# A change to a kernel

A Trainium2 kernel in Tile. Each change is traced through the code before it is run; then its result is given, and at the end why.

## The inputs

From the reference program:

~~~python
D_MODEL = 1024
BATCH = 1
SEQ = 512
DEPTH = 1
HEAD_DIM = 64
MIX_WIDTH = D_MODEL
FOX_WIDTH = MIX_WIDTH // 2
SB_WIDTH = MIX_WIDTH - FOX_WIDTH
N_FOX_HEADS = FOX_WIDTH // HEAD_DIM
N_SB_HEADS = SB_WIDTH // HEAD_DIM
IN_PROJ_WIDTH = 3 * FOX_WIDTH + 3 * SB_WIDTH + N_FOX_HEADS
Q_BLOCK = 128
N_MEM = 256
N_XATTN_HEADS = 4
XATTN_HEAD_DIM = D_MODEL // N_XATTN_HEADS
N_GROUPS = 4
EXPERTS_PER_GROUP = 4
N_EXPERTS = N_GROUPS * EXPERTS_PER_GROUP
TOP_K_IN_GROUP = 2
D_FF_EXPERT = D_MODEL // 4
EPS = 1e-6
kernel_name = "hymba_fox_stickbreak_hmoe_layer"
_drawn_inputs = setup_inputs
def setup_inputs(seed: int = 0) -> dict:
    key = jax.random.key(seed)
    ks = jax.random.split(key, 24)
    f32 = jnp.float32
    nrm = lambda k, shape, scale: jax.random.normal(k, shape, f32) * scale
    gain = lambda k, shape: 1.0 + 0.02 * jax.random.normal(k, shape, f32)
    L = DEPTH
    return {
        "x": jax.random.normal(ks[0], (BATCH, SEQ, D_MODEL), f32),
        "mem": jax.random.normal(ks[1], (BATCH, N_MEM, D_MODEL), f32),
        "norm_mix": gain(ks[2], (L, D_MODEL)),
        "w_in": nrm(ks[3], (L, D_MODEL, IN_PROJ_WIDTH), D_MODEL ** -0.5),
        "b_forget": 3.0 + 0.5 * jax.random.normal(ks[4], (L, N_FOX_HEADS), f32),
        "norm_fox_out": gain(ks[5], (L, FOX_WIDTH)),
        "norm_sb_out": gain(ks[6], (L, SB_WIDTH)),
        "w_out": nrm(ks[7], (L, MIX_WIDTH, D_MODEL), MIX_WIDTH ** -0.5),
        "norm_xattn": gain(ks[8], (L, D_MODEL)),
        "norm_mem": gain(ks[9], (L, D_MODEL)),
        "w_xq": nrm(ks[10], (L, D_MODEL, D_MODEL), D_MODEL ** -0.5),
        "w_xkv": nrm(ks[11], (L, D_MODEL, 2 * D_MODEL), D_MODEL ** -0.5),
        "w_xo": nrm(ks[12], (L, D_MODEL, D_MODEL), D_MODEL ** -0.5),
        "norm_ffn": gain(ks[13], (L, D_MODEL)),
        "w_router_group": nrm(ks[14], (L, D_MODEL, N_GROUPS), D_MODEL ** -0.5),
        "b_router_group": nrm(ks[15], (L, N_GROUPS), 0.01),
        "w_router_expert": nrm(ks[16], (L, D_MODEL, N_EXPERTS), D_MODEL ** -0.5),
        "b_router_expert": nrm(ks[17], (L, N_EXPERTS), 0.01),
        "w_exp_gate": nrm(ks[18], (L, N_EXPERTS, D_MODEL, D_FF_EXPERT), D_MODEL ** -0.5),
        "w_exp_up": nrm(ks[19], (L, N_EXPERTS, D_MODEL, D_FF_EXPERT), D_MODEL ** -0.5),
        "w_exp_down": nrm(ks[20], (L, N_EXPERTS, D_FF_EXPERT, D_MODEL), D_FF_EXPERT ** -0.5),
        "norm_final": gain(ks[21], (D_MODEL,)),
    }
def setup_inputs(seed=0):
    import zlib
    import numpy as np
    out = dict(_drawn_inputs(seed))
    spreads = {}
    factors = {'norm_fox_out': 3.122,
     'norm_sb_out': 3.081,
     'norm_xattn': 8.0,
     'norm_mem': 8.0,
     'norm_ffn': 2.87,
     'b_router_group': 64.0,
     'b_router_expert': 6.866,
     'norm_final': 7.56}
    for name, (base, spread) in spreads.items():
        noise = np.random.default_rng([zlib.crc32(name.encode()), seed]).standard_normal(out[name].shape)
        drawn = base * np.exp(spread * noise) if base else spread * noise
        out[name] = __import__('jax').numpy.asarray(drawn.astype(out[name].dtype))
    for name, factor in factors.items():
        out[name] = (out[name] * factor).astype(out[name].dtype)
    return out
~~~

## The kernel

This version passes the check below. Parts that the changes do not touch are left out, as marked.

~~~python
import itertools
from contextlib import ExitStack
import numpy as np
import concourse.bass as bass
import concourse.tile as tile
from concourse import mybir
from concourse.bass import ds
from concourse.masks import make_identity
F32 = mybir.dt.float32
F32R = mybir.dt.float32r
BF = mybir.dt.bfloat16
I32 = mybir.dt.int32
AF = mybir.ActivationFunctionType
OP = mybir.AluOpType
AX = mybir.AxisListType
PSUM = bass.MemoryType.PSUM
DRAM = bass.MemoryType.DRAM
S = 512
D = 1024
NT = 4
KT = 8
M = 256
HD = 64
NH = 8
XH = 4
NE = 16
FF = 256
CAP = 128
EPS = 1e-6
NEG = -1e30
LATE = NE - 2
def layer(ctx, tc, a, out, dbg=None):
# ... lines 33 to 41 left out
    def pool(c, name, bufs=1, space=None, side=None):
        kw = dict(name=name, bufs=bufs, reuse_waits="tile")
        if space is not None:
            kw["space"] = space
        if side is not None:
            kw["side"] = side
        return c.enter_context(tc.tile_pool(**kw))
# ... lines 49 to 53 left out
    W = {}
    def ring(**kinds):
        for kind, ps in kinds.items():
            W[kind] = itertools.cycle([(p, n) for p, n in ps for _ in range(n)])
    def wtile(kind, shape, dt):
        p, n = next(W[kind])
        return p.tile([128] + shape, dt, name=kind, bufs=n)
    def wload(src, shape):
        raw = wtile("w", shape, F32)
        o = 0
        for s in src:
            n = s.shape[-1]
            nc.sync.dma_start(raw[:, :, o:o + n], s)
            o += n
        return raw
    def wsplit(raw, shape):
        h = wtile("wh", shape, F32R)
        l = wtile("wl", shape, F32R)
        nc.scalar.copy(h, raw)
        nc.vector.tensor_sub(l, raw, h)
        return h, l
    def wget(src, shape):
        return wsplit(wload([src], shape), shape)
    def kmaj(w, cols):
        return w[:, cols].rearrange("(k p) c -> p k c", p=128)
    def rstd_of(ss, width):
        v = small.tile([128, 1], F32, name="rv")
        y = small.tile([128, 1], F32, name="ry")
        t = small.tile([128, 1], F32, name="rt")
        r = small.tile([128, 1], F32, name="rr")
        nc.scalar.activation(y, ss, AF.Ln, bias=eps, scale=1.0 / width)
        nc.scalar.activation(y, y, AF.Exp, scale=-0.5)
        nc.vector.tensor_scalar(v, ss, -0.5 / width, -0.5 * EPS, op0=OP.mult, op1=OP.add)
        nc.vector.scalar_tensor_tensor(t, y, y, v, op0=OP.mult, op1=OP.mult)
        nc.vector.scalar_tensor_tensor(r, t, 1.5, y, op0=OP.add, op1=OP.mult)
        return r
    def rms(wk, src, gain, dst, width):
        junk = wk.tile([128, D], BF, name="junk", bufs=1)
        ss = small.tile([128, 1], F32, name="ss")
        nc.scalar.activation(junk[:, :width], src, AF.Square, accum_out=ss)
        r = rstd_of(ss, width)
        nc.vector.scalar_tensor_tensor(dst, src, r, gain, op0=OP.mult, op1=OP.mult)
    def gain_bc(p, vec, width, bufs):
        g = p.tile([128, width], F32, name="gain", bufs=bufs)
        nc.gpsimd.dma_start(g, vec.partition_broadcast(128))
        return g
    def to_fm(ps, src, dh, dl, off, nk=8, k0=0):
        for half in range(nk // 4):
            pt = next(ps) if hasattr(ps, "__next__") else ps.tile([128, 4, 128], F32, name="tr")
            for j in range(4):
                k = half * 4 + j
                nc.tensor.transpose(pt[:, j, :], src[:, k * 128:(k + 1) * 128], ident)
            sl = (slice(None), slice(k0 + half * 4, k0 + half * 4 + 4), slice(off, off + 128))
            last = (nc.scalar.copy(dh[sl], pt), nc.vector.tensor_sub(dl[sl], pt, dh[sl]))
        return last
    def mm3(o, lhs, rhs, start, stop):
        (lh, ll), (rh, rl) = lhs, rhs
        nc.tensor.matmul(o, lh, rh, start=start, stop=False)
        nc.tensor.matmul(o, lh, rl, start=False, stop=False)
        nc.tensor.matmul(o, ll, rh, start=False, stop=stop)
    nc.scalar.preload_act_table_set("natural_log_exp_and_others")
    ident = consts.tile([128, 128], F32, name="ident")
    make_identity(nc, ident)
    eps = consts.tile([128, 1], F32, name="eps")
    nc.vector.memset(eps, EPS)
    identb = consts.tile([128, 128], BF, name="identb")
    nc.vector.tensor_copy(identb, ident)
    def affine(t, pattern, op, fill, base, cm):
        nc.gpsimd.affine_select(out=t, in_=t, pattern=pattern, compare_op=op,
                                fill=fill, base=base, channel_multiplier=cm)
    mark("ph1const")
    HO = hop.tile([128, NT, D], F32, name="HO")
# ... lines 126 to 130 left out
    negc = pc.tile([128, 128], BF, name="negc")
    nc.gpsimd.memset(negc, 0.0)
    affine(negc, [[1, 128]], OP.is_ge, NEG, 0, -1)
    negs = pc.tile([128, 128], BF, name="negs")
    nc.gpsimd.memset(negs, 0.0)
    affine(negs, [[1, 128]], OP.is_gt, NEG, 0, -1)
    tuneg = pc.tile([128, 512], F32, name="tuneg")
    nc.gpsimd.memset(tuneg, -1.0)
    affine(tuneg[:, 384:], [[-1, 128]], OP.is_ge, 0.0, 0, 1)
    one2 = pc.tile([2, S], F32, name="one2")
    nc.gpsimd.memset(one2, 1.0)
    vp = pool(c1, "vp", side="right")
    V = vp.tile([128, NT, D], F32, name="V")
    ps1 = ExitStack()
    pj = pool(ps1, "pj", bufs=2, space=PSUM)
    trp = pool(ps1, "trp", bufs=1, space=PSUM)
    zp = pool(ps1, "zp", bufs=1, space=PSUM)
    lgp = pool(ps1, "lgp", bufs=1, space=PSUM)
# ... lines 149 to 151 left out
    mh = mp.tile([128, KT, M], F32R, name="mh")
    ml = mp.tile([128, KT, M], F32R, name="ml")
    cu = ExitStack()
    up = pool(cu, "up", side="left")
    uh = up.tile([128, KT, S], F32R, name="uh")
    ul = up.tile([128, KT, S], F32R, name="ul")
    def three():
        while True:
            for p, n in ((trp, "tr"), (lgp, "lg"), (op_, "o4")):
                yield p.tile([128, 4, 128], F32, name=n)
    mark("norm")
    crow = pc.tile([64, S], F32R, name="crow")
    def forget(ff):
        fe = nw.tile([128, NT, 8], F32, name="fe", bufs=1)
# ... lines 166 to 168 left out
        lf = nw.tile([128, NT, 64], F32, name="lf", bufs=1)
# ... lines 170 to 172 left out
        cps = zp.tile([64, S], F32, name="Z", bufs=3)
# ... lines 174 to 176 left out
        ctmp = nw.tile([64, S], F32R, name="ctmp", bufs=1)
# ... lines 178 to 180 left out
    def v_load(g, c, only=None):
        lo = g * 1536 + 1024 + c * 256
        extra = g == 0 and c == 0
        raws = []
        for kh in (range(2) if only is None else (only,)):
            rows = w_in[kh * 512:(kh + 1) * 512, :].rearrange("(k p) c -> p k c", p=128)
            srcs = [rows[:, :, lo:lo + 256]] + ([rows[:, :, 3072:3080]] if extra else [])
            raws.append(wload(srcs, [4, 264 if extra else 256]))
        return raws
    def v_split(raws):
        return [wsplit(raw, list(raw.shape[1:])) for raw in raws]
    def v_tile(g, c, ws, t, ff=None):
        n = 264 if ff else 256
        tl = slice(t * 128, (t + 1) * 128)
        vps = pj.tile([128, n], F32, name="pj")
        for k in range(KT):
            h, l = ws[k // 4]
            mm3(vps, (uh[:, k, tl], ul[:, k, tl]), (h[:, k % 4, :], l[:, k % 4, :]),
                k == 0, k == KT - 1)
        nc.scalar.copy(V[:, t, g * 512 + c * 256:g * 512 + c * 256 + 256], vps[:, 0:256])
        if ff:
            nc.vector.tensor_add(ff[0][:, t, :], vps[:, 256:264], ff[1])
    def v_proj(g, c):
        extra = g == 0 and c == 0
        raws = v_load(g, c)
        with ExitStack() as after:
            for r in (done if extra else ()):
                after.enter_context(tc.issue_after(r.ins))
            ws = v_split(raws)
        if extra:
            bf = nw.tile([128, 8], F32, name="bf", bufs=1)
            nc.gpsimd.dma_start(bf, a["b_forget"][0].partition_broadcast(128))
            ff = nw.tile([128, NT, 8], F32, name="ff", bufs=1)
        for t in range(NT):
            v_tile(g, c, ws, t, (ff, bf) if extra else None)
        if extra:
            forget(ff)
    def qk_proj(g, p):
        res = []
        for which in range(2):
            lo = g * 1536 + which * 512 + p * 128
            h, l = wget(kmaj(w_in, slice(lo, lo + 128)), [KT, 128])
            ps = pj.tile([128, S], F32, name="pj")
            for k in range(KT):
                mm3(ps, (h[:, k, :], l[:, k, :]), (uh[:, k, :], ul[:, k, :]), k == 0, k == KT - 1)
            th = qk.tile([128, S], F32R, name="th", bufs=2)
            tl = qk.tile([128, S], F32R, name="tl", bufs=2)
            if which == 0:
                nc.scalar.activation(th, ps, AF.Copy, scale=0.125)
                nc.vector.scalar_tensor_tensor(tl, ps, 0.125, th, op0=OP.mult, op1=OP.subtract)
            else:
                nc.scalar.copy(th, ps)
                nc.vector.tensor_sub(tl, ps, th)
# ... lines 234 to 236 left out
        for hh in range(2):
            P = slice(hh * 64, hh * 64 + 64)
            QQ = qk.tile([128, S], F32R, name="QQ", bufs=6)
            KH = qk.tile([128, S], F32R, name="KH", bufs=6)
            parts = [(QQ, 0, qh[P, :]), (QQ, 64, ql[P, :]), (KH, 0, kh[P, :]), (KH, 64, kh[P, :])]
            if g:
                KL = qk.tile([128, S], F32R, name="KL", bufs=3)
                parts += [(KL, 0, kl[P, :]), (KL, 64, kl[P, :])]
                heads.append(((QQ, QQ), (KH, KL)))
            else:
                h = 2 * p + hh
                QX = qk.tile([66, S], F32R, name="QX", bufs=3)
                KX = qk.tile([66, S], F32R, name="KX", bufs=3)
# ... lines 250 to 252 left out
            for dst, o, src in parts:
                n = src.shape[0]
                src = src if src.dtype == F32 else src.bitcast(F32)
                nc.sync.dma_start(dst[o:o + n, :].bitcast(F32), src)
        return heads
    def av(o, i, pT, vcol):
        for s in range(i, NT):
            nc.tensor.matmul(o, pT[:, s - i, :], V[:, s, vcol:vcol + HD], start=s == i, stop=s == NT - 1)
    def transposed(p, w, copy):
        pt = trp.tile([128, NT, 128], F32, name="tr")
        for s in range(w // 128):
            nc.tensor.transpose(pt[:, s, :], p[:, s * 128:(s + 1) * 128], ident)
        pT = wk.tile([128, NT, 128], F32, name="pT", bufs=3)
        copy(pT[:, :w // 128, :], pt[:, :w // 128, :])
        return pT
    def fox_head(h, ops):
        Q, K = ops
        for i in range(NT):
# ... lines 271 to 273 left out
            lg = lgp.tile([128, S], F32, name="lg")
# ... lines 275 to 277 left out
            nm = small.tile([128, 1], F32, name="nm")
            nc.vector.reduce_max(nm, lg[:, :w], axis=AX.X, negate=True)
            p = wk.tile([128, S], F32, name="p", bufs=2)
            sm = small.tile([128, 1], F32, name="sm")
            nc.scalar.activation(p[:, :w], lg[:, :w], AF.Exp, bias=nm, scale=1.0, accum_out=sm)
            rs = small.tile([128, 1], F32, name="rs")
            nc.vector.reciprocal(rs, sm)
            pT = transposed(p, w, nc.vector.tensor_copy)
            o4 = op_.tile([128, HD], F32, name="o4")
            av(o4, i, pT, h * HD)
            nc.scalar.activation(HO[:, i, h * HD:(h + 1) * HD], o4, AF.Copy, scale=rs)
    def exp(o, src):
        nc.scalar.activation(o, src, AF.Exp)
    def sb_head(h, ops):
        Q, K = ops
        o4 = op_.tile([128, NT, HD], F32, name="o4")
        for blocks in ((0,), (1, 3), (2,)):
            z = zp.tile([128, 512], F32, name="Z", bufs=3)
# ... lines 296 to 305 left out
            e = wk.tile([128, 512], F32, name="sa", bufs=6)
# ... lines 307 to 310 left out
            c = wk.tile([128, 512], F32, name="sa", bufs=6)
# ... lines 312 to 325 left out
    g_mix = nw.tile([128, D], F32, name="gain", bufs=2)
# ... lines 327 to 332 left out
    for t in range(NT):
        if t:
            rms(nw, xts[t], g_mix, xts[t], D)
        else:
            junk = nw.tile([128, D], BF, name="junk", bufs=1)
            sh = small.tile([128, 2], F32, name="ssf")
            ss = small.tile([128, 1], F32, name="ss")
# ... lines 340 to 360 left out
    g_mem = nw.tile([128, D], F32, name="gain", bufs=2)
    nc.sync.dma_start(g_mem, a["norm_mem"][0].partition_broadcast(128))
    for t in range(2):
        xt = nw.tile([128, D], F32, name="mt", bufs=2)
# ... lines 365 to 389 left out
    kh_ = kmp.tile([128, KT, M], F32R, name="kmh")
    kl_ = kmp.tile([128, KT, M], F32R, name="kml")
    vm = kmp.tile([128, 2, D], F32, name="vm")
    for j2 in range(4):
        kps = pj.tile([128, 2, M], F32, name="pj")
# ... lines 395 to 403 left out
    def xv_weights(c):
        lo = D + c * 256
        return [wget(w_xkv[kh * 512:(kh + 1) * 512, lo:lo + 256].rearrange("(k p) c -> p k c", p=128), [4, 256])
                for kh in range(2)]
    def xv_proj(c, ws, ps, nm):
        vps = ps.tile([128, 2, 256], F32, name=nm)
        for t in range(2):
            tl = slice(t * 128, (t + 1) * 128)
            for k in range(KT):
                h, l = ws[k // 4]
                mm3(vps[:, t, :], (mh[:, k, tl], ml[:, k, tl]),
                    (h[:, k % 4, :], l[:, k % 4, :]), k == 0, k == KT - 1)
        nc.scalar.copy(vm[:, :, c * 256:(c + 1) * 256], vps)
# ... lines 417 to 422 left out
    pj = pool(ps2, "pj2", bufs=2, space=PSUM)
    trp = pool(ps2, "trp2", bufs=2, space=PSUM)
    lgp = pool(ps2, "lgp2", bufs=2, space=PSUM)
    wp2 = pool(cw, "wp2", side="right")
# ... lines 427 to 431 left out
    def fm_pair(p):
        return (p.tile([128, KT, S], F32R, name="fmh", bufs=1),
                p.tile([128, KT, S], F32R, name="fml", bufs=1))
    def token_major_proj(lhs, w, finish, then, ahead=None):
        lh, ll = lhs
        def unit(nh, kc):
            cs = slice(nh * 512, nh * 512 + 512)
            return wget(w[kc * 256:(kc + 1) * 256, cs].rearrange("(k p) c -> p k c", p=128), [2, 512])
        def mms(ps, t, kc, hl):
            h, l = hl
            tl = slice(t * 128, (t + 1) * 128)
            for kk in range(2):
                k = kc * 2 + kk
                mm3(ps, (lh[:, k, tl], ll[:, k, tl]), (h[:, kk, :], l[:, kk, :]), k == 0, k == KT - 1)
        pss = [pj.tile([128, 512], F32, name="pj" + "ab"[t % 2]) for t in range(NT)]
# ... lines 447 to 455 left out
        for t in range(NT):
            ps = pj.tile([128, 512], F32, name="pja")
# ... lines 458 to 463 left out
    g_mx = nw.tile([128, D], F32, name="gain", bufs=1)
    nc.gpsimd.dma_start(g_mx[:, 0:512], a["norm_fox_out"][0].partition_broadcast(128))
    nc.gpsimd.dma_start(g_mx[:, 512:1024], a["norm_sb_out"][0].partition_broadcast(128))
    for t in range(NT):
        u = fma.tile([128, D], F32, name="u", bufs=2)
        rms(nw, HO[:, t, 0:512], g_mx[:, 0:512], u[:, 0:512], 512)
        rms(nw, HO[:, t, 512:1024], g_mx[:, 512:1024], u[:, 512:1024], 512)
        to_fm(trp, u, mx[0], mx[1], t * 128)
    xv_proj(1, ws, lgp, "lg")
    def add_x(t, cs, ps):
        xr = fma.tile([128, 512], F32, name="xr", bufs=2)
        nc.sync.dma_start(xr, x2[t * 128:(t + 1) * 128, cs])
        nc.vector.tensor_add(HO[:, t, cs], ps, xr)
    ux = fm_pair(fmb)
    g_xa = gain_bc(nw, a["norm_xattn"][0], D, 1)
    def norm_xattn(t):
        u = fma.tile([128, D], F32, name="u", bufs=2)
        rms(nw, HO[:, t, :], g_xa, u, D)
        to_fm(trp, u, ux[0], ux[1], t * 128)
    mark("outproj")
    token_major_proj(mx, w_out, add_x, norm_xattn)
# ... lines 485 to 490 left out
    def look(h2, t):
        tl = slice(t * 128, (t + 1) * 128)
        lg = lgp.tile([128, 2, M], F32, name="lg")
# ... lines 494 to 498 left out
        nm = small.tile([128, 2], F32, name="nm2")
        nc.vector.reduce_max(nm, lg, axis=AX.X, negate=True)
        p = fma.tile([128, 2, M], F32, name="xp", bufs=2)
        sm = small.tile([128, 2], F32, name="sm2")
# ... lines 503 to 505 left out
        rs = small.tile([128, 2], F32, name="rs2")
# ... lines 507 to 509 left out
    def gathered(h2, t, p):
        tl = slice(t * 128, (t + 1) * 128)
        pt = trp.tile([128, 2, 2, 128], F32, name="tr")
# ... lines 513 to 515 left out
        pT = fma.tile([128, 2, 2, 128], F32, name="xpT", bufs=2)
        nc.vector.tensor_copy(pT, pt)
        ops = trp.tile([128, 4, 128], F32, name="tr")
# ... lines 519 to 529 left out
    for j in range(KT):
# ... lines 531 to 533 left out
        ps = pj.tile([128, S], F32, name="pj" + "ab"[j % 2])
# ... lines 535 to 549 left out
    NPRE = NEP + 3
    def esplit(raw, n):
        return wsplit(raw, [2, 512] if n % 6 < 4 else [1, D])
    def eslot(n, shape, dt):
        r = n % (NPRE + NEP2)
        p, bufs = (ep, NEP) if r < NEP else (wp, 3) if r < NPRE else (ep2[0], NEP2)
        return p.tile([128] + shape, dt, name="w", bufs=bufs)
    spare = iter(range(6 * NE, 12 * NE))
    def etile(shape, dt=F32):
        return eslot(next(spare), shape, dt)
    def eunit(n):
        e, u = divmod(n, 6)
        if u < 4:
# ... lines 563 to 565 left out
            shape = [2, 512]
        else:
            src = [a["w_exp_down"][0, e][(u - 4) * 128:(u - 3) * 128, :].unsqueeze(1)]
            shape = [1, D]
# ... lines 570 to 577 left out
    T = dram.tile([S, D], F32, name="T")
    Y = dram.tile([LATE * CAP + 1, D], F32, name="Y")
    G = dram.tile([S, NE], F32, name="G")
    zero8 = rt.tile([128, 8], F32, name="zero8")
    nc.gpsimd.memset(zero8, 0.0)
    nc.gpsimd.dma_start(Y[LATE * CAP:, :].rearrange("o (p c) -> (o p) c", p=128), zero8)
    grow = nw.tile([KT, 128], F32, name="gain", bufs=1)
    nc.gpsimd.dma_start(grow, a["norm_ffn"][0].rearrange("(k p) -> k p", p=128))
    gps = lgp.tile([128, KT], F32, name="lg")
    nc.tensor.transpose(gps, grow, ident[0:KT, 0:KT])
    gT = rp.tile([128, KT], F32, name="gT")
    nc.vector.tensor_copy(gT, gps)
    wr = rt.tile([128, KT, 20], F32, name="wr")
# ... lines 591 to 593 left out
    wra = rt.tile([128, KT, 64], F32R, name="wra")
    wrb = rt.tile([128, KT, 64], F32R, name="wrb")
# ... lines 596 to 601 left out
    both = rt.tile([64, 20], F32, name="both")
# ... lines 603 to 605 left out
    br = rt.tile([128, 20], F32, name="br")
    nc.gpsimd.dma_start(br[:, 0:4], a["b_router_group"][0].partition_broadcast(128))
    nc.gpsimd.dma_start(br[:, 4:20], a["b_router_expert"][0].partition_broadcast(128))
    R = rp.tile([128, NT, 20], F32, name="R")
    def rtile(shape, name, dt=F32):
        return rp.tile([128] + shape, dt, name=name)
    before = rt.tile([128, 4, 2, 4], F32, name="before")
# ... lines 613 to 615 left out
    picks = rt.tile([128, 5, 4], F32, name="picks")
# ... lines 617 to 621 left out
    iop = rp.tile([128, CAP], BF, name="iop")
    nc.gpsimd.iota(iop, pattern=[[1, CAP]], base=1, channel_multiplier=0,
                   allow_small_or_imprecise_dtypes=True)
    tokc = rp.tile([128, NT, 2], BF, name="tokc")
# ... lines 626 to 636 left out
    A = rtile([NT, NE], "A", BF)
    posm = rtile([NT, NE], "posm")
    rps = lgp.tile([64, NT, 128], F32, name="lg")
    def router_half(t, half):
        cs = slice(half * 512, half * 512 + 512)
        th = rt.tile([128, 4, 128], F32R, name="tfh", bufs=2)
        tl = rt.tile([128, 4, 128], F32R, name="tfl", bufs=2)
        to_fm(trp, HO[:, t, cs], th, tl, 0, nk=4)
        junk = nw.tile([128, D], BF, name="junk", bufs=1)
        nc.scalar.activation(junk[:, 0:512], HO[:, t, cs], AF.Square, accum_out=ss2[:, t, half:half + 1])
# ... lines 647 to 652 left out
    pps = lgp.tile([128, NT + 1, NE], F32, name="lg")
    pick = rt.tile([128, NT, CAP], F32, name="pick")
    def small_tile(w, name):
        return small.tile([128, w], F32, name=name)
    def route(t):
        rT = rt.tile([64, 128], F32, name="rT", bufs=2)
        W["rT"] = nc.scalar.copy(rT, rps[:, t, :])
        ss = small_tile(1, "ss")
        nc.vector.tensor_add(ss, ss2[:, t, 0:1], ss2[:, t, 1:2])
        r = rstd_of(ss, D)
        pt = trp.tile([128, 20], F32, name="tr")
        nc.tensor.matmul(pt, rT, both, start=True, stop=True)
        nc.vector.scalar_tensor_tensor(R[:, t, :], pt, r, br, op0=OP.mult, op1=OP.add)
        x = R[:, t, :].rearrange("p (s j) -> p s j", s=5)
        xi = x.unsqueeze(3).to_broadcast([128, 5, 4, 4])
        xj = x.unsqueeze(2).to_broadcast([128, 5, 4, 4])
        beat = rt.tile([128, 5, 4, 2, 4], F32, name="beat", bufs=2)
# ... lines 670 to 675 left out
        q = rt.tile([128, 5, 4], F32, name="q", bufs=2)
# ... lines 677 to 685 left out
        u = rt.tile([128, D], F32, name="un", bufs=1)
        nc.vector.scalar_tensor_tensor(u, HO[:, t, :], r, g_ff, op0=OP.mult, op1=OP.mult)
        nc.sync.dma_start(T[t * 128:(t + 1) * 128, :], u)
        W["pick"] = nc.vector.tensor_scalar(pick[:, t, :], iop, posm[:, t, 0:1], r, op0=OP.is_equal, op1=OP.mult)
    def picked(t):
        for k in range(KT):
            nc.tensor.matmul(xs[k // 4][:, k % 4, :], HO[:, t, k * 128:(k + 1) * 128], pick[:, t, :],
                             start=t == 0 and k % 4 == 0, stop=t == NT - 1, skip_group_check=True)
    def add_h(t, cs, ps):
        nc.vector.tensor_add(HO[:, t, cs], ps, HO[:, t, cs])
        router_half(t, cs.start // 512)
    pre = []
    def ahead():
        pre.extend(eunit(n) for n in range(NEP))
# ... lines 700 to 702 left out
    xs = [pj.tile([128, 4, 128], F32, name="pjb") for _ in range(2)]
# ... lines 704 to 708 left out
    cnt = rp.tile([128, NE], F32, name="cnt")
    nc.vector.tensor_copy(cnt, pps[:, NT, :])
    def token_lists(psp, nm, lo, hi):
        cols = range(lo, hi)
        ips = psp.tile([128, len(cols), 5], F32, name=nm)
        for n, c in enumerate(cols):
            oh = rp.tile([128, NT, CAP], BF, name="oh", bufs=2)
            for t in range(NT):
                nc.vector.tensor_scalar(oh[:, t, :], iop, posm[:, t, c:c + 1], None, op0=OP.is_equal)
                rhs = tokc[:, t, :] if c < LATE else tokw[:, t, c - LATE, :]
                nc.tensor.matmul(ips[:, n, 0:rhs.shape[-1]], oh[:, t, :], rhs, start=t == 0,
                                 stop=t == NT - 1)
        s = rp.tile([128, len(cols)], F32, name="lists", bufs=2)
        nc.vector.reduce_sum(s, ips[:, :, 0:2], axis=AX.X)
        done = nc.vector.tensor_copy(idx[:, lo:hi], s)
        if lo >= LATE:
            n = slice(lo - LATE, lo - LATE + 1)
            nc.vector.tensor_scalar(lidx[:, n], s, 1.0, None, op0=OP.add)
            nc.vector.reduce_sum(lw[:, n], ips[:, :, 2:5], axis=AX.X)
        return done
    tokw = rp.tile([128, NT, NE - LATE, 5], BF, name="tokw")
    lidx = rp.tile([128, NE - LATE], F32, name="lidx")
    lw = rp.tile([128, NE - LATE], F32, name="lw")
    idx = rp.tile([128, NE], I32, name="idx")
    cnti = rp.tile([128, NE + 1], I32, name="cnti")
    slots, places = [], []
    w1 = rp.tile([128, NT], F32, name="w1")
    w2 = rp.tile([128, NT], F32, name="w2")
    oh1 = rtile([NT, NE], "oh1")
    oh2 = rtile([NT, NE], "oh2")
    def gate_weights():
        gm = rtile([NT], "gm")
        nc.vector.reduce_max(gm, R[:, :, 0:4], axis=AX.X)
        nc.vector.scalar_tensor_tensor(oh1, rank[:, :, 1:5, :].rearrange("p t g e -> p t (g e)"), 0.0, A,
                                       op0=OP.is_equal, op1=OP.mult)
        ge = rtile([NT, 4], "ge")
        nc.vector.tensor_sub(ge, R[:, :, 0:4], gm.unsqueeze(2).to_broadcast([128, NT, 4]))
        nc.scalar.activation(ge, ge, AF.Exp)
        gs = rtile([NT], "gs")
        nc.vector.reduce_sum(gs, ge, axis=AX.X)
        gv = rtile([NT], "gv")
        nc.vector.reciprocal(gv, gs)
        nc.vector.tensor_sub(oh2, A, oh1)
        dm = rtile([NT], "dm")
        dl = rtile([NT, NE], "dl")
        nc.vector.tensor_sub(dl, oh2, oh1)
        nc.vector.tensor_mul(dl, dl, R[:, :, 4:20])
        nc.vector.reduce_sum(dm, dl, axis=AX.X)
        nc.scalar.activation(dm, dm, AF.Exp)
        dn = rtile([NT], "dn")
        nc.vector.tensor_scalar(dn, dm, 1.0, None, op0=OP.add)
        nc.vector.reciprocal(dn, dn)
        nc.vector.tensor_mul(w1, gv, dn)
        nc.vector.tensor_mul(w2, w1, dm)
        gate = [rtile([NT, NE], f"gate{n}") for n in range(2)]
        for x, oh, w in ((gate[0], oh1, w1), (gate[1], oh2, w2)):
            nc.vector.tensor_mul(x, oh, w.unsqueeze(2).to_broadcast([128, NT, NE]))
        nc.vector.tensor_add(gate[0], gate[0], gate[1])
        nc.sync.dma_start(G.rearrange("(t p) e -> p t e", p=128), gate[0])
        for n in range(NE - LATE):
            nc.vector.tensor_copy(tokw[:, :, n, 0:2], tokc)
        lt = gate[0][:, :, LATE:]
        for n in range(2, 5):
            nc.vector.tensor_copy(tokw[:, :, :, n], lt)
            if n < 4:
                nc.vector.tensor_sub(gate[1][:, :, LATE:], lt, tokw[:, :, :, n])
                lt = gate[1][:, :, LATE:]
    def slot_numbers():
        for n, oh in enumerate((oh1, oh2)):
            sl = rtile([NT, NE], "sl")
            pv = rtile([NT], f"pv{n}")
            ev = rtile([NT], f"ev{n}")
            nc.vector.tensor_mul(sl, posm, oh)
            nc.vector.reduce_sum(pv, sl, axis=AX.X)
            nc.vector.tensor_scalar(pv, pv, -1.0, None, op0=OP.add)
            nc.vector.tensor_mul(sl, oh, ebase.unsqueeze(1).to_broadcast([128, NT, NE]))
            nc.vector.reduce_sum(ev, sl, axis=AX.X)
            ok = rtile([NT], f"ok{n}")
            nc.vector.tensor_scalar(ok, pv, float(CAP), None, op0=OP.is_lt)
            nc.vector.scalar_tensor_tensor(ok, ev, float(LATE * CAP), ok, op0=OP.is_lt, op1=OP.mult)
            sf = rtile([NT], f"sf{n}")
            nc.vector.tensor_add(sf, pv, ev)
            nc.vector.scalar_tensor_tensor(sf, sf, float(-LATE * CAP), ok, op0=OP.add, op1=OP.mult)
            nc.vector.tensor_scalar(sf, sf, float(LATE * CAP), None, op0=OP.add)
            si = rp.tile([128, NT], I32, name=f"slot{n}")
            nc.vector.tensor_copy(si, sf)
            slots.append(si)
            places.append((pv, ev))
        cmax = rp.tile([128, 1], F32, name="cmax")
        nc.vector.reduce_max(cmax, cnt, axis=AX.X)
        nc.vector.tensor_copy(cnti[:, 0:NE], cnt)
        nc.vector.tensor_copy(cnti[:, NE:NE + 1], cmax)
    mark("lists")
    token_lists(lgp, "lg", 0, 1)
    c2.close()
    c3 = ExitStack()
    ep2[0] = pool(c3, "ep2", side="right")
    xp = pool(c3, "xp", side="right")
    def xtiles():
        return [xp.tile([128, KT, 128], F32R, name=n, bufs=2) for n in ("xh", "xl")]
    x = xtiles()
    xf = xp.tile([128, KT, 128], F32, name="y", bufs=2)
    for half in range(2):
        ks = slice(half * 4, half * 4 + 4)
        nc.vector.tensor_mul(xf[:, ks, :], xs[half], gT[:, ks].unsqueeze(2).to_broadcast([128, 4, 128]))
        nc.scalar.copy(x[0][:, ks, :], xf[:, ks, :])
        W["xl"] = nc.vector.tensor_sub(x[1][:, ks, :], xf[:, ks, :], x[0][:, ks, :])
    ps2.close()
    def overflow():
        Y2 = dram.tile([NE * 3 * CAP, D], F32, name="Y2")
        P2 = dram.tile([NE * 128, NT], F32, name="P2")
        wg = a["w_exp_gate"][0].rearrange("e d f -> (e d) f")
        wu = a["w_exp_up"][0].rearrange("e d f -> (e d) f")
        wd = a["w_exp_down"][0].rearrange("e f d -> (e f) d")
        most = nc.values_load(cnti[0:1, NE:NE + 1], min_val=0, max_val=S)
        with tc.If(most > CAP), ExitStack() as co:
            xo = pool(co, "xo", side="right")
            ps = pool(co, "ops", bufs=2, space=PSUM)
            zero = xo.tile([128, D], F32, name="zero")
            nc.vector.memset(zero, 0.0)
            oslots, ow = [], []
            for n, ((pv, ev), w) in enumerate(zip(places, (w1, w2))):
                wo = xo.tile([128, NT], F32, name=f"wo{n}")
                nc.vector.scalar_tensor_tensor(wo, pv, float(CAP), w, op0=OP.is_ge, op1=OP.mult)
                of = xo.tile([128, NT], F32, name=f"of{n}")
                nc.vector.tensor_scalar(of, pv, -float(CAP), 0.0, op0=OP.add, op1=OP.max)
                nc.vector.scalar_tensor_tensor(of, ev, 3.0, of, op0=OP.mult, op1=OP.add)
                oi = xo.tile([128, NT], I32, name=f"oslot{n}")
                nc.vector.tensor_copy(oi, of)
                oslots.append(oi)
                ow.append(wo)
            for e in range(NE):
                nc.sync.dma_start(P2[e * 128:(e + 1) * 128, :], posm[:, :, e])
            with tc.For_i(0, NE, 1) as e:
                pe = xo.tile([128, NT], F32, name="pe")
                nc.sync.dma_start(pe, P2[ds(e * 128, 128), :])
                for r in range(3):
                    n_e = nc.values_load(cnti[0:1, ds(e, 1)], min_val=0, max_val=S)
                    rows = Y2[ds(e * 3 * CAP + r * CAP, CAP), :]
                    with tc.If(n_e > CAP * (r + 1)) as more:
                        ior = xo.tile([128, CAP], F32, name="ior")
                        nc.vector.tensor_scalar(ior, iop, float(CAP * (r + 1)), None, op0=OP.add)
                        ips = ps.tile([128, 2], F32, name="ips", bufs=1)
                        for t in range(NT):
                            oh = xo.tile([128, CAP], BF, name="ooh", bufs=2)
                            nc.vector.tensor_scalar(oh, ior, pe[:, t:t + 1], None, op0=OP.is_equal)
                            nc.tensor.matmul(ips, oh, tokc[:, t, :], start=t == 0, stop=t == NT - 1)
                        sl = xo.tile([128, 1], F32, name="osl")
                        nc.vector.reduce_sum(sl, ips, axis=AX.X)
                        oidx = xo.tile([128, 1], I32, name="oidx")
                        nc.vector.tensor_copy(oidx, sl)
                        xe = xo.tile([128, D], F32, name="oxe")
                        nc.gpsimd.indirect_dma_start(
                            out=xe, out_offset=None, in_=T[:, :],
                            in_offset=bass.IndirectOffsetOnAxis(ap=oidx[:, :1], axis=0))
                        xT = xo.tile([128, KT, 128], F32, name="oxT")
                        for half in range(2):
                            pt = ps.tile([128, 4, 128], F32, name="opt")
                            for j in range(4):
                                k = half * 4 + j
                                nc.tensor.transpose(pt[:, j, :], xe[:, k * 128:(k + 1) * 128], ident)
                            nc.scalar.copy(xT[:, half * 4:half * 4 + 4, :], pt)
                        gu = ps.tile([128, 2 * FF], F32, name="ogu", bufs=1)
                        for c in range(4):
                            w = xo.tile([128, 2, 2 * FF], F32, name="ow", bufs=1)
                            for o, src in ((0, wg), (FF, wu)):
                                nc.sync.dma_start(w[:, :, o:o + FF],
                                                  src[ds(e * D + c * 256, 256), :].rearrange(
                                                      "(k p) f -> p k f", p=128))
                            for kk in range(2):
                                k = c * 2 + kk
                                nc.tensor.matmul(gu, xT[:, k, :], w[:, kk, :], start=k == 0,
                                                 stop=k == KT - 1)
                        sg = xo.tile([128, FF], F32, name="osg")
                        nc.scalar.activation(sg, gu[:, 0:FF], AF.Silu)
                        nc.vector.tensor_mul(sg, gu[:, FF:2 * FF], sg)
                        pt = ps.tile([128, 4, 128], F32, name="opt")
                        for f in range(2):
                            nc.tensor.transpose(pt[:, f, :], sg[:, f * 128:(f + 1) * 128], ident)
                        hT = xo.tile([128, 2, 128], F32, name="ohT")
                        nc.scalar.copy(hT, pt[:, 0:2, :])
                        wdt = xo.tile([128, 2, D], F32, name="owd")
                        nc.sync.dma_start(wdt, wd[ds(e * FF, FF), :].rearrange(
                            "(f p) d -> p f d", p=128))
                        y = xo.tile([128, D], F32, name="oy")
                        for nh in range(2):
                            cs = slice(nh * 512, nh * 512 + 512)
                            dp = ps.tile([128, 512], F32, name="odn")
                            for f in range(2):
                                nc.tensor.matmul(dp, hT[:, f, :], wdt[:, f, cs], start=f == 0,
                                                 stop=f == 1)
                            nc.scalar.copy(y[:, cs], dp)
                        nc.sync.dma_start(rows, y)
                    with more.Else():
                        nc.sync.dma_start(rows, zero)
            for t in range(NT):
                for n in range(2):
                    g = xo.tile([128, D], F32, name="oxe")
                    nc.gpsimd.indirect_dma_start(
                        out=g, out_offset=None, in_=Y2[:, :],
                        in_offset=bass.IndirectOffsetOnAxis(ap=oslots[n][:, t:t + 1], axis=0))
                    nc.vector.scalar_tensor_tensor(HO[:, t, :], g, ow[n][:, t:t + 1], HO[:, t, :],
                                                   op0=OP.mult, op1=OP.add)
            g_fin = gain_bc(xo, a["norm_final"], D, 1)
            for t in range(NT):
                ot = xo.tile([128, D], F32, name="oxe")
                rms(xo, HO[:, t, :], g_fin, ot, D)
                nc.sync.dma_start(out[t * 128:(t + 1) * 128, :], ot)
    xes = {}
    def gather(e):
        xe = xp.tile([128, D], F32, name="xe", bufs=3)
        nc.gpsimd.indirect_dma_start(out=xe, out_offset=None, in_=T[:, :],
                                     in_offset=bass.IndirectOffsetOnAxis(ap=idx[:, e:e + 1], axis=0))
        xes[e] = xe
    mark("experts")
    ps3 = ExitStack()
    gup = pool(ps3, "gup", bufs=2, space=PSUM)
    trp = pool(ps3, "trp3", bufs=2, space=PSUM)
    dnp = pool(ps3, "dnp", bufs=4, space=PSUM)
    raws, ylate = {}, []
    sws = {}
    def slot_weights(e):
        sw = xp.tile([128, NE], F32, name="sw", bufs=3)
        nc.gpsimd.indirect_dma_start(out=sw, out_offset=None, in_=G[:, :],
                                     in_offset=bass.IndirectOffsetOnAxis(ap=idx[:, e:e + 1], axis=0))
        sws[e] = sw[:, e:e + 1]
    def head(e):
        for n in range(6 * e, 6 * e + 6):
            raws[n] = pre[n] if n < NPRE else eunit(n)
        if e == 0:
            return
        x = xtiles()
        to_fm(trp, xes[e], *x, 0)
        if e + 2 < NE:
            gather(e + 2)
        if e < LATE - 1:
            slot_weights(e + 1)
        return x
    def gate_up(e, x):
        xh, xl = x
        gu = gup.tile([128, 2 * FF], F32, name="gu")
        for c in range(4):
            n = 6 * e + c
            with ExitStack() as after:
                for r in gates.get(n, ()):
                    after.enter_context(tc.issue_after(r.ins))
                h, l = esplit(raws[n], n)
            for kk in range(2):
                k = c * 2 + kk
                mm3(gu, (xh[:, k, :], xl[:, k, :]), (h[:, kk, :], l[:, kk, :]), k == 0, k == KT - 1)
        return gu
    head(0)
    gates = {n: (W["rT"], W["pick" if n < 1 else "xl"]) for n in range(4)}
    token_lists(trp, "tr", 1, 4)
    gather(1)
    gather(2)
    gate_weights()
    slot_weights(0)
    slot_weights(1)
    for e in range(NE):
        xn = head(e + 1) if e + 1 < NE else None
        gu = gate_up(e, x)
        x = xn
        if e + 4 < NE:
            token_lists(trp, "tr", e + 4, e + 5)
        if e == 2:
            slot_numbers()
        sg = xp.tile([128, FF], F32, name="sg", bufs=1)
        silu = nc.scalar.activation(sg, gu[:, 0:FF], AF.Silu)
        hid = xp.tile([128, FF], F32, name="hid", bufs=1)
        nc.vector.tensor_mul(hid, gu[:, FF:2 * FF], sg)
        pt = trp.tile([128, 4, 128], F32, name="tr")
        for f in range(2):
            nc.tensor.transpose(pt[:, f, :], hid[:, f * 128:(f + 1) * 128], ident)
        hh = xp.tile([128, 128], F32R, name="hh", bufs=2)
        hl = xp.tile([128, 128], F32R, name="hl", bufs=2)
        hf = xp.tile([128, 128], F32, name="hf", bufs=2)
        nc.scalar.copy(hh, pt[:, 0, :])
        nc.vector.tensor_copy(hf, pt[:, 1, :])
        nc.vector.tensor_sub(hl, pt[:, 0, :], hh)
        n = 6 * e + 4
        dh, dl = esplit(raws[n], n)
        late = e >= LATE
        if late:
            y = [etile([2, 512], F32R) for _ in range(2)]
            ylate.append(y)
        else:
            y = xp.tile([128, D], F32, name="y", bufs=2)
        for nh in range(2):
            cs = slice(nh * 512, nh * 512 + 512)
            dp = dnp.tile([128, 512], F32, name="dn")
            mm3(dp, (hh, hl), (dh[:, 0, cs], dl[:, 0, cs]), True, False)
            nc.tensor.matmul(dp, hf, raws[n + 1][:, 0, cs], start=False, stop=True)
            if late:
                w = lw[:, e - LATE:e - LATE + 1]
                nc.scalar.activation(y[0][:, nh, :], dp, AF.Copy, scale=w)
                nc.vector.scalar_tensor_tensor(y[1][:, nh, :], dp, w, y[0][:, nh, :],
                                               op0=OP.mult, op1=OP.subtract)
            else:
                nc.scalar.activation(y[:, cs], dp, AF.Copy, scale=sws[e])
        if not late:
            nc.sync.dma_start(Y[e * CAP:(e + 1) * CAP, :], y)
        if e == LATE:
            for n in range(2):
                for t in range(NT):
                    nc.gpsimd.indirect_dma_start(
                        out=HO[:, t, :], out_offset=None, in_=Y[:, :],
                        in_offset=bass.IndirectOffsetOnAxis(ap=slots[n][:, t:t + 1], axis=0),
                        compute_op=OP.add)
    with tc.issue_after(silu.ins):
        nc.scalar.preload_act_table_set("natural_log_exp_and_others")
    mark("combine")
    g_fin = etile([D])
    nc.gpsimd.dma_start(g_fin, a["norm_final"].partition_broadcast(128))
    P = etile([NE - LATE, NT, 128], F32R)
    for n in range(NE - LATE):
        for t in range(NT):
            nc.vector.tensor_scalar(P[:, n, t, :], iop, float(t * 128), lidx[:, n:n + 1],
                                    op0=OP.add, op1=OP.is_equal)
    junk = etile([2, 512], F32)
    for t in range(NT):
        ss = small.tile([128, 2], F32, name="ssf")
        for nh in range(2):
            cs = slice(nh * 512, nh * 512 + 512)
            cp = dnp.tile([128, 512], F32, name="dn")
            for n in range(NE - LATE):
                for part in range(2):
                    nc.tensor.matmul(cp, P[:, n, t, :], ylate[n][part][:, nh, :],
                                     start=n == 0 and part == 0, stop=n == 1 and part == 1)
            nc.vector.tensor_add(HO[:, t, cs], cp, HO[:, t, cs])
            nc.scalar.activation(junk[:, nh, :], HO[:, t, cs], AF.Square, accum_out=ss[:, nh:nh + 1])
        st = small.tile([128, 1], F32, name="ss")
        nc.vector.tensor_add(st, ss[:, 0:1], ss[:, 1:2])
        r = rstd_of(st, D)
        ot = etile([2, 512])
        for nh in range(2):
            cs = slice(nh * 512, nh * 512 + 512)
            nc.vector.scalar_tensor_tensor(ot[:, nh, :], HO[:, t, cs], r, g_fin[:, cs],
                                           op0=OP.mult, op1=OP.mult)
            nc.sync.dma_start(out[t * 128:(t + 1) * 128, cs], ot[:, nh, :])
    c3.close()
    cw.close()
    ps3.close()
    overflow()
_INS = ["x", "mem", "norm_mix", "w_in", "b_forget", "norm_fox_out", "norm_sb_out", "w_out",
        "norm_xattn", "norm_mem", "w_xq", "w_xkv", "w_xo", "norm_ffn", "w_router_group",
        "b_router_group", "w_router_expert", "b_router_expert", "w_exp_gate", "w_exp_up",
        "w_exp_down", "norm_final"]
def kernel(**inputs):
    import concourse.bacc as _bacc
    from concourse.bass_utils import run_bass_kernel_spmd as _run
    nc = _bacc.Bacc("TRN2", target_bir_lowering=False, num_devices=1)
    arrays, aps = {}, {}
    for name in _INS:
        arr = np.ascontiguousarray(inputs[name][:, ::-1] if name == "x" else inputs[name])
        arrays[f"in_{name}_dram"] = arr
        aps[name] = nc.dram_tensor(f"in_{name}_dram", arr.shape, mybir.dt.from_np(arr.dtype),
                                   kind="ExternalInput").ap()
    o = nc.dram_tensor("out_0_dram", (1, S, D), F32, kind="ExternalOutput").ap()
    with tile.TileContext(nc) as tc, ExitStack() as ctx:
        layer(ctx, tc, aps, o[0])
    r = _run(nc, [arrays], core_ids=[0])
    return np.ascontiguousarray(r.results[0]["out_0_dram"][:, ::-1])
~~~

## The check

Each version is built for the chip and then run in the instruction-level simulator with its race detector on. The run must end, and the outputs must be finite and agree with the reference within bounds. A version can fail by a data race, a semaphore race, a deadlock, NaN or inf, wrong values, a read of memory that it has not written, or a refusal by the build. The simulator fills memory that was never written with NaN and refuses most reads of bytes that still belong to an earlier tile. Tile gives a tile its slot at its first write; tiles of one tag take their slots in the order in which the code first writes them, while other ready work may be reordered; a deadlock over slots is found when the kernel is built.

## Change 1, to the kernel above

~~~diff
--- before.py
+++ after.py
@@ -959,15 +959,19 @@
         return gu
     head(0)
     gates = {n: (W["rT"], W["pick" if n < 1 else "xl"]) for n in range(4)}
-    token_lists(trp, "tr", 1, 4)
+    token_lists(trp, "tr", 1, 2)
     gather(1)
-    gather(2)
-    gate_weights()
-    slot_weights(0)
-    slot_weights(1)
     for e in range(NE):
+        if e == 0:
+            gu = gate_up(e, x)
+            token_lists(trp, "tr", 2, 4)
+            gather(2)
+            gate_weights()
+            slot_weights(0)
+            slot_weights(1)
         xn = head(e + 1) if e + 1 < NE else None
-        gu = gate_up(e, x)
+        if e:
+            gu = gate_up(e, x)
         x = xn
         if e + 4 < NE:
             token_lists(trp, "tr", e + 4, e + 5)
~~~

### Trace

1. The diff, in order.
   - `token_lists(trp, "tr", 1, 4)` becomes `token_lists(trp, "tr", 1, 2)`. It touches PSUM tag "tr" (trp3, 2 bufs), "oh" (2), "lists" (2) and `idx[:, 1:2]`.
   - `gather(2)`, `gate_weights()`, `slot_weights(0)` and `slot_weights(1)` leave the place before the loop. They touch "xe" (3), "sw" (3), `G`, `oh1`, `oh2` and `tokw`.
   - At e == 0, `gate_up(0, x)` now comes first ("gu", 2 bufs, and the wh/wl rings). Then come `token_lists(trp, "tr", 2, 4)`, `gather(2)`, `gate_weights()` and the two slot weights.
   - `head(1)` follows all of them instead of preceding `gate_up(0, x)`.
   - For e ≥ 1, `gate_up(e, x)` stays after `head(e + 1)`.

2. Python names. Is `x` the right pair at the early call? `x = xtiles()` is filled by `nc.scalar.copy(x[0][:, ks, :], ...)` and by the subtraction into `x[1]`, for both halves, before `ps2.close()`. Nothing rebinds layer's `x` before the loop; `route`'s `x` is local. At e=0 `gu` is set in the first branch, `if e:` skips, and `x = xn` installs expert 1's pair. At e=1, `head(2)` makes the next pair and `gate_up(1, x)` uses expert 1's. At e=15, `xn` is None and `gate_up(15, x)` uses the pair from `head(15)`. Each expert gets exactly one `gate_up`.

3. Raw weights and gates. `gate_up(0)` reads `raws[0]` to `raws[3]`. `head(0)` sets `raws[n]` for n = 0..5 and stands before the loop. `gates` is also defined before it, and holds `W["rT"]` with `W["pick"]` for n=0 and with `W["xl"]` for n=1..3. All of these instructions are traced earlier, so the `issue_after` edges point backwards and close no loop.

4. The "w" slots. `head(1)` now asks for units 6..11 after units 0..3 have been split. `eunit` is partly left out, and so is NEP, so the exact slot of each unit cannot be named. Does the order within a tag change? Units still come in ascending n: 0..5 in `head(0)` or `pre`, then 6..11. A load that reuses a slot of units 0..3 stands after its readers in the code. That adds no dependence on later code.

5. The wh/wl rings. In the expert phase only `esplit` draws from them in the printed lines. Previously the sequence was units 0,1,2,3 in `gate_up(0)`, then unit 4 in expert 0's down step, then 6,7,8,9. After the change it is the same sequence, because no `esplit` lies in the moved calls or in `head`. So `next(W[kind])` hands out the same pools in the same order. The h and l of each of units 0 to 3 are released by its six matmuls of `mm3`, which need only x, h and l, none of them produced by the moved calls.

6. Tag "tr", 2 bufs. New order: ips(1), ips(2..3), two tiles in `to_fm` of `head(1)`, ips(4), then expert 0's `pt`. Could the third allocation wait on something behind it? It needs ips(1) released, whose last reader is `reduce_sum(s, ips[:, :, 0:2])`, already traced. The fourth can take the slot of ips(2..3), released again by its own `reduce_sum`. Each `to_fm` tile ends with its copy and subtraction. No holder of a slot needs a later "tr" tile, so no cycle forms.

7. PSUM contents of the lists. `ips` is [128, 1, 5], then [128, 2, 5] F32: 20 and 40 bytes, within one bank. For c = 2, then 3, four matmuls run with start at t=0 and stop at t=3, into columns 0:2 of their own row. Does the second column's start harm the first? The Trainium skill's PSUM page says that the first-matmul flag clears bits over the bank and not data, and that matmuls complete in order. Column 2's group is finished by then, and its sums stay. `tokc` has width 2, so columns 2:5 are unwritten; the reader takes `0:2` only, and `lo >= LATE` (14) is false, so the `2:5` read is skipped.

8. The index list by hand. `idx[:, 0:1]` comes from the earlier call with lgp, `1:2` from the new first call, `2:4` from the second, and 4 onward from `token_lists(trp, "tr", e + 4, e + 5)`. Readers: `gather(1)` after 1:2, `gather(2)` after 2:4, `slot_weights(0)` and `(1)` on columns 0 and 1. `head(1)` calls `gather(3)` and `slot_weights(2)`, columns 3 and 2. Had `head(1)` been ahead of the second call, column 3 would be unwritten; it is behind it. `head(2)` at e=1 gathers 4, whose list was made at e=0. All of these are written first.

9. Tags "oh" and "lists". The "lists" tiles are now [128,1] and [128,2] where one [128,3] stood; they share two slots, each released after the copy into `idx`. "oh" stays one tile per column, released after its four matmuls. Sizes do not grow.

10. "xe" and "sw", 3 bufs each. Gathers come in order 1, 2, 3; the fourth, at `head(2)`, takes the slot of expert 1, read in `head(1)`. Slot weights come in order 0, 1, 2; the fourth, index 3, is made in `head(2)` at e=1 and takes the slot of 0, whose reads `scale=sws[e]` lie in e=0's down step. Order and counts are as before the change.

11. `gate_weights`. It writes `G` by a DMA and `slot_weights` reads `G[:, :]` afterwards, so the DRAM tile dependence still runs from write to read. Its inputs R, A, rank and tokc come from earlier routing; `rank`'s allocation is unseen, but the call has only moved later. Readers of `oh1`/`oh2` (`slot_numbers` at e == 2), of `w1`/`w2` (`overflow`) and of `tokw` (list 14, made at e=10) all remain after it.

12. Engine neighbours. On ScalarE, four weight copies now precede the two Exp activations, and expert 0's Silu still follows them in the code. Could a wrong table be active? The Trainium skill's ScalarE page says that a back-end pass puts a load before each activation needing one. On VectorE, the four l subtractions precede the gating arithmetic; they wait on weights and on earlier gates only. On TensorE, 24 × 4 / 4 = 24 matmuls (8 k-tiles × 3) into `gu` precede the second list. `gu` is read by Silu and the multiply by sg in e=0 and holds one of two gup slots until then; expert 1's takes the other.

13. The early `gu` against banks of the closed ps2 pools. gup 2 + trp3 2 + dnp 4 = 8 banks, unchanged. If `gu` falls on a bank of `xs`, the multiplies into `xf` are its readers, and the matmuls need x, which derives from them. For any other old tile, the readers are traced before the pool closes, and Tile carries the slot's release into the new first write.

14. Forecast. No fault was found on any schedule. The riskiest access is `gather(3)` in `head(1)`, which needs `idx[:, 3:4]`; `token_lists(trp, "tr", 2, 4)` writes it earlier in the same e == 0 iteration. The remaining doubt is in unseen lines such as `eunit`. The arithmetic is the same, so the check should be met.

Verdict before the run: it passes the check (chance of passing: 91 in 100).

### Result

The version passed the check.

## Why change 1 passed

A near version read memory that it had not written, or went out of bounds:

~~~text
RuntimeError: Attempt to read data for sbuf tensor idx_5201 (id: 835) accessed memory that's uninitialized
~~~

From that version to this one:

~~~diff
--- before.py
+++ after.py
@@ -959,17 +959,19 @@
         return gu
     head(0)
-    gates = {n: (W["rT"], W["pick" if n < 4 else "xl"]) for n in range(4)}
+    gates = {n: (W["rT"], W["pick" if n < 1 else "xl"]) for n in range(4)}
     token_lists(trp, "tr", 1, 2)
     gather(1)
-    gate_weights()
-    slot_weights(0)
-    slot_weights(1)
     for e in range(NE):
-        xn = head(e + 1) if e + 1 < NE else None
-        gu = gate_up(e, x)
-        x = xn
         if e == 0:
+            gu = gate_up(e, x)
             token_lists(trp, "tr", 2, 4)
             gather(2)
+            gate_weights()
+            slot_weights(0)
+            slot_weights(1)
+        xn = head(e + 1) if e + 1 < NE else None
+        if e:
+            gu = gate_up(e, x)
+        x = xn
         if e + 4 < NE:
             token_lists(trp, "tr", e + 4, e + 5)
~~~

The place where this could most easily have broken is the column order of `idx`. At e = 0 `head(1)` runs `gather(e + 2)`, which is `gather(3)` reading `idx[:, 3:4]`, and then `slot_weights(2)`, which reads `idx[:, 2:3]`. In the passing version `token_lists(trp, "tr", 2, 4)` stands before `xn = head(e + 1)` and writes both columns through `nc.vector.tensor_copy(idx[:, lo:hi], s)`.

The near version had `xn = head(e + 1)` first and that list call after it. The only columns written by then were 0 and 1. Its message names `idx_5201` as uninitialized. It gives no column, but `gather(3)` is the likely first reader, since `slot_weights(2)` follows it.

`gate_up(0, x)` could move ahead of `head(1)` because its `raws[0]` to `raws[3]` come from `head(0)` and its `x` from the `xf` block. The moved `gate_weights()` still writes `G` before the slot weights read it. The other diff line, on `gates`, changes only which earlier instruction the splits of units 1 to 3 follow.

The rule comes from the code and the message: Tile orders a read after writes already traced, and a write placed later cannot feed it.

On a chip. No chip run of this version is shown, and a pass in the simulator leaves that open.

The trace in hindsight. Step 8 decided it: "Had `head(1)` been ahead of the second call, column 3 would be unwritten" is what the near version did.

Step 12 is false in "they wait on weights and on earlier gates only". `nc.vector.tensor_sub(l, raw, h)` also reads `h`, so each subtraction waits for ScalarE's `nc.scalar.copy(h, raw)`. The verdict does not rest on it.

Step 4 rested on the left-out `eunit` and NEP, step 11 on the unseen allocation of `rank`, and step 13 argued by cases, since the bank on which `gu` lands is not shown. The result settles that the build found no slot deadlock and that the simulator found no race there; it does not show which slots or banks were used.

To carry over. When list building is split and moved into a loop that prefetches ahead, take each prefetch's largest index (here `gather(e + 2)` inside `head(e)`, which the loop calls as `head(e + 1)`) and check that the call writing that column stands earlier in the code.
